# A change to a kernel

A Trainium2 kernel in raw Bass. Each change is traced through the code before it is run; then its result is given, and at the end why.

## The inputs

From the reference program:

~~~python
D_MODEL = 1024
BATCH = 1
SEQ = 256
DEPTH = 2
HEAD_DIM = 64
N_RET = 6
N_NSA = 6
N_KV = 2
HPG = N_NSA // N_KV
N_GM = 4
GM_DIM = 64
RET_W = N_RET * HEAD_DIM
NSA_W = N_NSA * HEAD_DIM
GM_W = N_GM * GM_DIM
MIX_W = RET_W + NSA_W + GM_W
RET_CHUNK = 128
CMP_LEN = 32
CMP_STRIDE = 16
SEL_BLOCK = 64
N_SEL = 16
WINDOW = 512
Q_BLOCK = 128
GM_CHUNK = 128
N_BUCKETS = 32
MAX_DISTANCE = 128
ROPE_THETA = 10000.0
D_FF = -(-8 * D_MODEL // (3 * 256)) * 256
SPLIT_SIZES = (RET_W, RET_W, RET_W, RET_W, NSA_W, 3 * 2 * N_KV * HEAD_DIM, 3 * N_NSA, 2 * GM_W)
IN_W = sum(SPLIT_SIZES)
EPS = 1e-6
BIG = 1e9
NEG = -1e30
N_EVEN = (DEPTH + 1) // 2
N_ODD = DEPTH // 2
HGRN_DIM = D_MODEL // 2
HGRN_HEAD_DIM = 128
HGRN_HEADS = HGRN_DIM // HGRN_HEAD_DIM
HGRN_CHUNK = 64
S5_DIM = D_MODEL - HGRN_DIM
S5_GROUP = 16
S5_GROUPS = S5_DIM // S5_GROUP
S5_STATE = 64
S5_DT_MIN = 1e-3
S5_DT_MAX = 1e-1
EVEN_IN = 4 * HGRN_DIM + S5_DIM
MLA_HEADS = 8
MLA_Q_RANK = 384
MLA_KV_RANK = 256
CONV_W = 3
def setup_inputs(seed=0):
    out = dict(first_inputs(seed))
    for name, value in second_inputs(seed + 1).items():
        if name != "x":
            out[name + "_2"] = value
    return out
def setup_inputs(seed=0):
    import zlib
    import numpy as np
    out = dict(_drawn_inputs(seed))
    spreads = {}
    factors = {'nsa_q_gain': 8.0,
     'nsa_k_gain': 8.0,
     'gm_b': 5.1,
     'norm_mix_g_2': 3.899,
     'norm_ffn_g_2': 3.883,
     'final_norm_g_2': 8.285,
     'hgrn_norm_g_2': 8.0,
     's5_a_re_2': 64.0,
     's5_a_im_2': 47.624,
     's5_log_dt_2': 50.2,
     's5_b_re_2': 64.0,
     's5_b_im_2': 64.0,
     's5_c_re_2': 64.0,
     's5_c_im_2': 64.0,
     's5_b_glu_2': 25.153,
     'mla_q_norm_g_2': 8.0,
     'mla_kv_norm_g_2': 8.0,
     'ffn_conv_b_2': 5.701}
    for name, (base, spread) in spreads.items():
        noise = np.random.default_rng([zlib.crc32(name.encode()), seed]).standard_normal(out[name].shape)
        drawn = base * np.exp(spread * noise) if base else spread * noise
        out[name] = __import__('jax').numpy.asarray(drawn.astype(out[name].dtype))
    for name, factor in factors.items():
        out[name] = (out[name] * factor).astype(out[name].dtype)
    return out
~~~

## The kernel

This version passes the check below. Parts that the changes do not touch are left out, as marked.

~~~python
from contextlib import ExitStack
import numpy as np
import concourse.bass as bass
from concourse import mybir
F32 = mybir.dt.float32
F32R = mybir.dt.float32r
I32 = mybir.dt.int32
ALU = mybir.AluOpType
ACT = mybir.ActivationFunctionType
AX_X = mybir.AxisListType.X
P = 128
T = 256
NT = T // P
D = 1024
KC = D // P
DEPTH = 2
HD = 64
NH = 6
HPG = 3
RET_W = NH * HD
IN_W = 3218
O_RQ, O_RK, O_RV, O_RG = 0, RET_W, 2 * RET_W, 3 * RET_W
O_NQ = 4 * RET_W
O_KV = O_NQ + RET_W
O_NG = O_KV + 768
O_GM = O_NG + 18
GM_W = 256
NCMP = 15
# ... lines 29 to 31 left out
FSTEP = 2
# ... lines 33 to 37 left out
NBUCKET = 32
LINE = 512
HG = 4
HC = 64
# ... lines 42 to 45 left out
MQ, MKV, MR, MN, MV = 384, 256, 64, 128, 128
# ... lines 47 to 53 left out
def shape_constants():
    f = np.float32
    p = np.arange(P)
    ident = np.eye(P, dtype=f)
    triu = (p[:, None] <= p[None, :]).astype(f)
    tri64 = np.concatenate([triu[:HC, :HC], triu[:HC, :HC]], 0)
    causal = np.zeros((P, T), f)
# ... lines 61 to 64 left out
    rope = np.stack([np.cos(ang), np.sin(ang)], 1).astype(f)
    rope = rope.reshape(NT, P, 2, half).transpose(1, 0, 2, 3)
# ... lines 67 to 69 left out
    decay = dec[:, :P, :].transpose(1, 0, 2).astype(f)
# ... lines 71 to 75 left out
    onehot = np.zeros((NBUCKET + 1, LINE), f)
# ... lines 77 to 79 left out
    cmask = (tok[:, None] >= cend[None]).astype(f).reshape(NT, P, NCMP).transpose(1, 0, 2)
    gmask = (((p // 16) % 2)[:, None] == np.arange(2)[None]).astype(f)
    freq = (f(10000.0) ** (-np.arange(0, MR, 2, dtype=f) / f(MR))).astype(f)
    return {
        "const_ident": ident, "const_triu": triu, "const_tri64": tri64, "const_causal": causal,
        "const_rope": rope, "const_decay": decay, "const_onehot": onehot, "const_cmask": cmask,
        "const_gmask": gmask, "const_freq": np.tile(freq[None], (P, 1)),
# ... lines 87 to 89 left out
        self.own, self.others = {}, {}
    def made(self, sem):
        self.own[sem.name] = self.own.get(sem.name, 0) + 1
        return self.own[sem.name]
    def next(self, sem, n=1):
        self.others[sem.name] = self.others.get(sem.name, 0) + n
        return self.others[sem.name]
# ... lines 97 to 99 left out
    def turn(self):
        return self.free[self.n % len(self.free)], self.n // len(self.free)
    def fill(self, name):
        self.at[name] = self.n
        self.n += 1
        return self.bank(name)
    def bank(self, name):
        return self.t[:, self.at[name] % len(self.full), :]
    def fills(self, name):
        return self.full[self.at[name] % len(self.full)], 1
    def filled(self, name):
        return self.full[self.at[name] % len(self.full)], self.at[name] // len(self.full) + 1
    def frees(self, name):
        return self.free[self.at[name] % len(self.free)], 1
    def freed(self, name):
        return self.free[self.at[name] % len(self.free)], self.at[name] // len(self.free) + 1
# ... lines 116 to 152 left out
def build(nc, a, out):
    ctx = ExitStack()
    with ctx:
        def sb(name, shape, dt=F32):
            return ctx.enter_context(nc.sbuf_tensor(name, shape, dt))
        def sem(name):
            return ctx.enter_context(nc.semaphore(name))
        bias_line = nc.dram_tensor("bias_line", [NH, P, LINE], F32, kind="Internal")
        x = sb("x", [P, NT, D])
        rows = sb("rows", [P, NT, D])
        hTh = sb("hTh", [P, KC, T], F32R)
        hTl = sb("hTl", [P, KC, T], F32R)
        NRAW, NPAIR, PIECE = 3, 3, 2048
        wraw = sb("wraw", [P, NRAW, PIECE])
        wpair = sb("wpair", [P, NPAIR, 2, PIECE], F32R)
        ident = sb("ident", [P, P])
        triu = sb("triu", [P, P])
        tri64 = sb("tri64", [P, HC])
        causal = sb("causal", [P, T])
        rope = sb("rope", [P, NT, 2, HD // 2])
        cmask = sb("cmask", [P, NT, NCMP])
        gmask = sb("gmask", [P, 2])
        freq = sb("freq", [P, MR // 2])
        NVEC = 97
        vecs = sb("vecs", [P, 3, NVEC])
# ... lines 178 to 183 stand in the diff
        sg = sb("sg", [P, 4, T])
        stage = sg[:].rearrange("p (b k) n -> p b (k n)", b=2)
        lbt = sb("lbt", [P, 16])
# ... lines 187 to 193 stand in the diff
                self.at = 0
            def __call__(self, pattern=None, n=0, rows=P, **dims):
                v = arena[0:rows, self.at:self.at + n]
                self.at += n
                assert self.at <= ARENA, self.at
# ... lines 199 to 201 left out
        decay = c1("p (h n) -> p h n", NH * T, h=NH)
        bias = c1("p (h n) -> p h n", NH * 3 * P, h=NH)
        peT = c1("p (j k) -> p j k", 2 * DEPTH * CMP_LEN, rows=HD, j=2 * DEPTH)
        gains = c1("p (l k d) -> p l k d", DEPTH * 4 * HD, l=DEPTH, k=4)
        gmws = c1("p (l g n) -> p l g n", DEPTH * 4 * P, l=DEPTH, g=4)
        cw2 = c1("p (j n) -> p j n", DEPTH * 2 * HD, rows=HD, j=2 * DEPTH)
# ... lines 208 to 216 left out
        onehot, line = blocks[0:NBUCKET + 1, 0:LINE], blocks[0:NH, LINE:2 * LINE]
# ... lines 218 to 224 left out
        vn = c1("p (t n) -> p t n", NT * GM_W, t=NT)
# ... lines 226 to 242 left out
        qTe = c2("p (h n) -> p h n", HG * T, h=HG)
# ... lines 244 to 261 left out
        zT = kk.rearrange("p t h n -> p (t h n)").rearrange("p (h n) -> p h n", h=4)
# ... lines 263 to 290 left out
        fg = c3(None, D)
        accum = ctx.enter_context(nc.psum_tensor("accum", [P, 4, COLS], F32))
        work = ctx.enter_context(nc.psum_tensor("work", [P, 4, COLS], F32))
        acc = Banks(accum, [sem(f"acc_full{i}") for i in range(4)], [sem(f"acc_free{i}") for i in range(4)])
        wk = Banks(work, [sem(f"work_full{i}") for i in range(4)], [sem(f"work_free{i}") for i in range(4)])
# ... lines 296 to 326 left out
        for g in range(5):
            if g in (2, 3):
                panel(("even", g), a["even_w_in_2"][0], D, (g * COLS, (g + 1) * COLS))
            else:
                for q in range(2):
                    c = g * COLS + q * T
                    piece((("even", g), q), a["even_w_in_2"][0][:, c:c + T].rearrange("(c p) n -> p c n", p=P), PIECE, c=KC)
        panel("glu", a["s5_w_glu_2"][0], SD, (0, SD))
        ODD_COLS = [(0, 512), (512, 704)]
        for g in range(2):
            panel(("out", 2, g), a["even_w_out_2"][0], D, OUT_COLS[g])
            panel(("out", 3, g), a["odd_w_out_2"][0], D, OUT_COLS[g])
            panel(("odd", g), a["odd_w_in_2"][0], D, ODD_COLS[g])
        for q in range(4):
# ... lines 341 to 347 stand in the diff
          head_sums head_scale nsa_rows nsa_turned blocks_ready blocks_read gelu_ready
          h1_ready kc_raw kc_rows kTc_ready scores_ready probs_ready probsT_ready pv_done
          cmp_scores cmp_exp cmp_probs cmp_turned gates_ready gm_rows silu_ready mixed
# ... lines 351 to 353 left out
          scanned states_ready s5_z glu_tanh z_gated
          odd_ready odd_rows odd_T qrope_rows qrope_T
# ... lines 356 to 365 stand in the diff
        vec(V_FFN, 16, a["ffn_norm"].rearrange("l (c p) -> (l c) p", p=P))
        vec(V_MIX2, 16, a["norm_mix_g_2"].rearrange("l (c p) -> (l c) p", p=P))
# ... lines 368 to 373 left out
        vec(V_GMB, 8, a["gm_b"].rearrange("l g p -> (l g) p"))
        vec(V_HG, 4, a["hgrn_norm_g_2"].rearrange("l (c p) -> (l c) p", p=P))
# ... lines 376 to 390 stand in the diff
        P2 += [(prm[:, 0, :], pview("s5_a_re_2")), (prm[:, 1, :], pview("s5_a_im_2"))]
        for g in range(2):
            P2.append((prm[64 * g:64 * g + 64, 2, :],
                       a["s5_log_dt_2"][0].rearrange("(i g) -> g i", g=2)[g].partition_broadcast(64)))
        block = ctx.enter_context(nc.Block())
        @block.tensor
        def _(pe):
            ln, own = Counts(), S["pe_chain"]
            mm = nc.tensor.matmul
            tr = nc.tensor.transpose
            def turn_rows(n, src, blocks):
                for t in range(NT):
                    for q in range(blocks // 4):
                        pe.wait_ge(*wk.turn())
                        b = wk.fill(("T", n, t, q))
                        for k in range(4):
                            c = (4 * q + k) * P
                            i = tr(b[:, k * P:(k + 1) * P], src[:, t, c:c + P], ident[:])
                        i.then_inc(*wk.fills(("T", n, t, q)))
# ... lines 410 to 420 left out
            def rows_by(name, width):
# ... lines 422 to 426 left out
                for u in range(KC // per):
                    pe.wait_ge(*W.parts((name, u)))
                    w = [m.rearrange("p (c n) -> p c n", c=per) for m in W.pair()]
                    for t in range(NT):
                        for k in range(per):
                            c = u * per + k
                            i = mm3(b[t][:, 0:width], hT_at(c, slice(t * P, (t + 1) * P)), [m[:, k, :] for m in w], c == 0, c == KC - 1)
                        if u == KC // per - 1:
                            i.then_inc(*acc.fills(name + (t,)))
                    if u < KC // per - 1:
                        piece_used(i)
# ... lines 438 to 445 stand in the diff
                    rows_by(("out", l, g), COLS)
            def ffn(n, tag):
                hT_of(n)
                y = []
                for q in range(4):
                    pe.wait_ge(*acc.turn())
                    y.append(acc.fill(("y", tag, q)))
                def gate_up(f):
# ... lines 454 to 456 left out
                    w = [m.rearrange("p (c h n) -> p c h n", c=KC, h=2) for m in W.pair()]
                    for h in range(2):
                        for c in range(KC):
                            i = mm3(b[:, h * T:(h + 1) * T], [m[:, c, h, :] for m in w], hT_at(c, slice(0, T)), c == 0, c == KC - 1)
                    i.then_inc(*wk.fills(("gu", tag, f)))
                    W.used(*wk.filled(("gu", tag, f)))
                def down(s):
# ... lines 464 to 473 stand in the diff
                                if f == FC - 1:
# ... lines 475 to 480 left out
                for s in range(NSTEP):
                    for f in range(FSTEP * s, FSTEP * s + FSTEP):
                        gate_up(f)
                    if s >= 1:
                        down(s - 1)
                down(NSTEP - 1)
            pe.wait_ge(S["params_in"], 16 * len(P1))
            pe.wait_ge(S["setup_ready"], ln.next(S["setup_ready"]))
            for k, n in enumerate((NVEC, 88, 88)):
                pe.wait_ge(*wk.turn())
                b = wk.fill(("vec", k))
                tr(b[:, 0:n], vraw[0:n, k, :], ident[0:n, 0:n]).then_inc(*wk.fills(("vec", k)))
            pe.wait_ge(*wk.turn())
            b = wk.fill(("pe",))
            tr(b[0:HD, 0:P], peraw, ident[:]).then_inc(*wk.fills(("pe",)))
            pe.wait_ge(*wk.turn())
            b = wk.fill(("line",))
            mm(b[0:NH, :], relb[:], onehot, start=True, stop=True).then_inc(*wk.fills(("line",)))
# ... lines 499 to 729 left out
            for n in range(NCH):
# ... lines 731 to 733 left out
                for h in range(HG):
                    dst = o[t][po:po + HC, h * P:(h + 1) * P]
# ... lines 736 to 740 left out
            for q in range(5):
                if q < 4:
                    for k in range(4):
                        pe.wait_ge(*wk.turn())
                        j = wk.n % 4
                        b = wk.fill(("bu", q, j))
# ... lines 747 to 752 stand in the diff
                    pe.wait_ge(*acc.turn())
                    b = acc.fill(("sy", q - 1))
                    for j in range(4):
                        r = slice(32 * j, 32 * j + 32)
                        mm(b[r, 0:T], cT[:, 0, q - 1, r], cz[:, j, :], start=True, stop=False)
                        mm(b[r, 0:T], cT[:, 1, q - 1, r], sz[:, j, :], start=False, stop=False)
                        mm(b[r, 0:T], cT[:, 1, q - 1, r], cw[:, j, :], start=False, stop=False)
                        i = mm(b[r, 0:T], cT[:, 2, q - 1, r], sw[:, j, :], start=False, stop=True)
                    i.then_inc(*acc.fills(("sy", q - 1)))
            pe.wait_ge(*W.load(("glu", 0)))
            w = W.plain().rearrange("p (c n) -> p c n", c=4)
            pe.wait_ge(S["s5_z"], ln.next(S["s5_z"], 4))
            for q in range(2):
                pe.wait_ge(*acc.turn())
                b = acc.fill(("glu", q))
                for k in range(2):
                    for c in range(4):
# ... lines 770 to 782 stand in the diff
            hT_of(("mix", 3))
            for g, (c0, c1_) in enumerate(ODD_COLS):
                rows_by(("odd", g), c1_ - c0)
            pe.wait_ge(S["odd_rows"], ln.next(S["odd_rows"]))
            for t in range(NT):
# ... lines 788 to 796 left out
                tr(b[:, 2 * P:3 * P], kr[:, t, :], ident[:]).then_inc(*wk.fills(("oT", t, 1)))
# ... lines 798 to 884 left out
        def _(act):
            ln, own = Counts(), S["act_chain"]
            fn = nc.scalar.activation
            def norm():
# ... lines 889 to 900 stand in the diff
                    act.wait_ge(*W.loaded(k))
                    if k >= NPAIR:
                        act.wait_ge(*W.emptied(k))
                    fn(W.pair(k)[0], W.source(k), ACT.Copy).then_inc(S["w_high"], 1)
                    highs[0] = k + 1
            def hT_high(n, t, q):
                act.wait_ge(*wk.freed(("T", n, t, q)))
                fn(hTh[:, 4 * q:4 * q + 4, t * P:(t + 1) * P], stage[:, q, :].rearrange("p (k n) -> p k n", k=4), ACT.Copy).then_inc(S["hT_high"], 1)
# ... lines 909 to 913 left out
            def mixed_high(l):
                for t in range(NT):
                    for q in range(2):
                        act.wait_ge(*wk.filled(("T", ("mixed", l), t, q)))
                        b = wk.bank(("T", ("mixed", l), t, q)).rearrange("p (k n) -> p k n", k=4)
                        fn(hTh[:, 4 * q:4 * q + 4, t * P:(t + 1) * P], b, ACT.Copy).then_inc(S["hT_high"], 1)
            def s5_steps(s):
                if s == 2:
                    act.wait_ge(S["s5_params_in"], 16 * len(P2))
# ... lines 923 to 934 left out
            def ffn(n, tag):
                normed_high(n)
                v = vecs[:, tag - 1, :] if tag >= 2 else None
                for s in range(NSTEP):
# ... lines 939 to 942 left out
                    for f in chunks:
# ... lines 944 to 949 left out
                        else:
                            fn(sg[:, f % 4, :], b[:, 0:T], ACT.Identity, scale=v[:, 44 + f:45 + f], bias=v[:, 66 + f:67 + f]).then_inc(S["conv_in"], 1)
# ... lines 952 to 955 left out
                    split_high(1)
                    for f in chunks:
                        act.wait_ge(*wk.freed(("gu", tag, f)))
                        if s >= 2:
                            act.wait_ge(S["down_done"], (NSTEP - 1) * tag + s - 1)
                        fn(hidh[:, f % 4, :], sg[:, f % 4, :], ACT.Copy).then_inc(S["hid_high"], 1)
                    if s:
# ... lines 963 to 983 stand in the diff
                    for t in range(NT):
                        act.wait_ge(*acc.filled(("in", l, g, t)))
                        b = acc.bank(("in", l, g, t))
                        fn(proj[:, t, c0:c1_], b[:, 0:c1_ - c0], ACT.Copy).then_inc(*acc.frees(("in", l, g, t)))
                    if g < 5:
                        split_high(1)
                split_high(1)
                for t in range(NT):
                    for k, dst in enumerate((qTr, kTr)):
                        act.wait_ge(*wk.filled(("rT", l, t, k)))
                        b = wk.bank(("rT", l, t, k))
                        fn(dst[:, :, t * P:(t + 1) * P], b[:, 0:384].rearrange("p (b n) -> p b n", b=3), ACT.Copy).then_inc(*wk.frees(("rT", l, t, k)))
# ... lines 996 to 998 left out
                fn(gate.rearrange("p t h b -> p t (h b)"), proj[:, :, O_NG:O_GM], ACT.Tanh, scale=0.5).then_inc(S["gates_ready"], 1)
                act.wait_ge(S["gates_ready"], ln.made(S["gates_ready"]))
                for j in range(2):
                    act.wait_ge(*wk.filled(("aT", l, j)))
                    b = wk.bank(("aT", l, j))
                    fn(aT[:, j].rearrange("p g n -> p (g n)"), b[0:HD, :], ACT.Copy).then_inc(*wk.frees(("aT", l, j)))
# ... lines 1005 to 1059 left out
            for g in (1, 0, 2, 3, 4):
                if g < 4:
                    split_high(1)
                for q in range(2):
                    act.wait_ge(*acc.filled(("even", g, q)))
                    b = acc.bank(("even", g, q))
                    if g == 1:
                        fn(lf[:, 2 * q:2 * q + 2, :].rearrange("p h n -> p (h n)"), b, ACT.Tanh, scale=0.5).then_inc(*acc.frees(("even", g, q)))
                    elif g in (0, 4):
                        dst = qTe if g == 0 else uT
                        fn(dst[:, 2 * q:2 * q + 2, :].rearrange("p h n -> p (h n)"), b, ACT.Copy).then_inc(*acc.frees(("even", g, q)))
                    else:
                        fn(eg[:, q, (g - 2) * 512:(g - 1) * 512], b, ACT.Copy).then_inc(*acc.frees(("even", g, q)))
# ... lines 1073 to 1082 left out
            fn(bcum, bcum, ACT.Exp, scale=-1.0).then_inc(S["hg_exp"], 1)
# ... lines 1084 to 1086 left out
            for t in range(NT):
                act.wait_ge(*wk.filled(("kkT", t)))
                b = wk.bank(("kkT", t))
                fn(kk[:, t].rearrange("p h n -> p (h n)"), b, ACT.Copy).then_inc(*wk.frees(("kkT", t)))
# ... lines 1091 to 1096 stand in the diff
                act.wait_ge(S["s5_z"], ln.made(S["s5_z"]))
            for q in range(2):
                act.wait_ge(*acc.filled(("glu", q)))
                b = acc.bank(("glu", q))
                for k in range(2):
                    i = fn(qTe[:, 2 * q + k, :], b[:, k * T:(k + 1) * T], ACT.Tanh, scale=0.5, bias=small2[:, 8 + 2 * q + k:9 + 2 * q + k])
                    if k:
                        i.then_inc(*acc.frees(("glu", q)))
                        act.wait_ge(*acc.freed(("glu", q)))
                    else:
                        i.then_inc(own, 1)
# ... lines 1108 to 1119 stand in the diff
            act.wait_ge(S["pos_arg"], ln.next(S["pos_arg"]))
            act.dma_start(fg, a["final_norm_g_2"].partition_broadcast(P)).then_inc(S["mla_in"], 16)
            fn(mang[:, 1], mang[:, 0], ACT.Abs).then_inc(own, 1)
            act.wait_ge(own, ln.made(own))
            fn(mang[:, 2], mang[:, 1], ACT.Sin, scale=-1.0, bias=halfpi[:]).then_inc(own, 1)
# ... lines 1125 to 1129 left out
            for g, (c0, c1_) in enumerate(ODD_COLS):
                for t in range(NT):
                    act.wait_ge(*acc.filled(("odd", g, t)))
                    b = acc.bank(("odd", g, t))
                    fn(oin[:, t, c0:c1_], b[:, 0:c1_ - c0], ACT.Copy).then_inc(*acc.frees(("odd", g, t)))
            for q in range(4):
                act.wait_ge(*acc.filled(("qn", q)))
                b = acc.bank(("qn", q))
                fn(qnT[:, 2 * q:2 * q + 2, :].rearrange("p h n -> p (h n)"), b, ACT.Copy).then_inc(*acc.frees(("qn", q)))
                act.wait_ge(*acc.filled(("qr", q)))
                b = acc.bank(("qr", q))
                fn(qr[:, :, q * P:(q + 1) * P], b[:, 0:T].rearrange("p (t n) -> p t n", t=NT), ACT.Copy).then_inc(*acc.frees(("qr", q)))
# ... lines 1142 to 1174 left out
            for t in range(NT):
                for q in range(2):
                    act.wait_ge(*acc.filled(("mo", t, q)))
                    b = acc.bank(("mo", t, q)).rearrange("p (k n) -> p k n", k=4)
                    fn(hTh[:, 4 * q:4 * q + 4, t * P:(t + 1) * P], b, ACT.Copy).then_inc(S["hT_high"], 1)
# ... lines 1180 to 1184 left out
        def _(pool):
            ln, own = Counts(), S["pool_chain"]
            tt, ts = nc.gpsimd.tensor_tensor, nc.gpsimd.tensor_scalar
# ... lines 1188 to 1191 left out
            nc.gpsimd.memset(relb[NBUCKET:NBUCKET + 1, :], NEG).then_inc(S["setup_ready"], 1)
            pool.wait_ge(S["setup_ready"], ln.made(S["setup_ready"]))
            def inverse_root(parts, c0, n, width, sem_):
                ts(rs[0:parts, c0:c0 + n], ss[0:parts, c0:c0 + n], 1.0 / width, EPS, ALU.mult, ALU.add).then_inc(own, 1)
# ... lines 1196 to 1204 stand in the diff
            def s5_tables():
                K = lambda k: prm[:, k, :]
# ... lines 1207 to 1212 left out
                ts(k1, th, 1.0 / TWO_PI, MAGIC, ALU.mult, ALU.add).then_inc(own, 1)
                pool.wait_ge(own, ln.made(own))
                ts(k1, k1, -MAGIC, None, ALU.add).then_inc(own, 1)
                pool.wait_ge(own, ln.made(own))
                for c in (CW1, CW2, CW3):
                    ts(k2, k1, -c, None, ALU.mult).then_inc(own, 1)
# ... lines 1219 to 1221 left out
                ts(th, th, PI_SAFE, -PI_SAFE, ALU.min, ALU.max).then_inc(S["s5_arg"], 1)
# ... lines 1223 to 1282 left out
                while n < T:
# ... lines 1284 to 1288 left out
                    tt(cosT[:, :, n:2 * n], A, B, ALU.subtract).then_inc(own, 1)
# ... lines 1290 to 1303 left out
                    ts(si, si, 2.0, None, ALU.mult).then_inc(own, 1)
                    pool.wait_ge(own, ln.made(own))
                    tt(co, k1, k2, ALU.subtract).then_inc(own, 1)
                    pool.wait_ge(own, ln.made(own))
                    n *= 2
            for l in range(DEPTH):
                norm()
                heads(4, 20, HD)
                heads(24, 8, HD)
                heads(36, 12, HD)
                heads(32, 2, HD, NCMP)
                norm()
            s5_tables()
            norm()
# ... lines 1318 to 1329 left out
            norm()
            norm()
# ... lines 1332 to 1338 stand in the diff
            v = nc.vector
            tt, ts, stt = v.tensor_tensor, v.tensor_scalar, v.scalar_tensor_tensor
            def over(ap, n):
                return ap.unsqueeze(len(ap.shape)).to_broadcast(list(ap.shape) + [n])
# ... lines 1343 to 1346 left out
            def split_low(n):
                for k in range(lows[0], min(lows[0] + n, len(W.split))):
                    dve.wait_ge(S["w_high"], k + 1)
                    hi, lo = W.pair(k)
                    tt(lo, W.source(k), hi, ALU.subtract).then_inc(S["w_low"], 1)
                    lows[0] = k + 1
            def into_hT(n, gain):
                def low(t, q):
                    c = (slice(None), slice(4 * q, 4 * q + 4), slice(t * P, (t + 1) * P))
                    dve.wait_ge(S["hT_high"], ln.next(S["hT_high"]))
                    tt(hTl[c], stage[:, q, :].rearrange("p (k n) -> p k n", k=4), hTh[c], ALU.subtract).then_inc(S["hT_ready"], 1)
# ... lines 1358 to 1384 left out
                    dve.sem_inc(S["x_ready"], 1)
# ... lines 1386 to 1394 left out
                            dve.sem_inc(S["x_ready"], 1)
# ... lines 1396 to 1419 left out
            def rotate(src, cos, sin, heads, tmp):
# ... lines 1421 to 1426 left out
                tt(lo, tmp[0], tmp[1], ALU.subtract).then_inc(own, 1)
# ... lines 1428 to 1430 left out
            def combine(l, t):
# ... lines 1432 to 1436 left out
                dst = rows[:, t, RET_W:2 * RET_W].rearrange("p (h d) -> p h d", d=HD)
                for br in range(3):
                    dve.wait_ge(*acc.filled(("no", l, t, br)))
                    b = acc.bank(("no", l, t, br))[:, 0:RET_W].rearrange("p (h d) -> p h d", d=HD)
                    o = dst if br == 0 else osum[:, t, :].rearrange("p (h d) -> p h d", d=HD)
                    tt(o, b, over(gate[:, t, :, br], HD), ALU.mult).then_inc(*acc.frees(("no", l, t, br)))
                    dve.wait_ge(*acc.freed(("no", l, t, br)))
                    if br:
# ... lines 1445 to 1450 stand in the diff
                v.tensor_copy(vecs[:, k, 0:n], b[:, 0:n]).then_inc(*wk.frees(("vec", k)))
                dve.wait_ge(*wk.freed(("vec", k)))
            dve.wait_ge(*wk.filled(("pe",)))
# ... lines 1454 to 1461 stand in the diff
            tt(lbt[:, 0:4], l0, lbt[:, 8:12], ALU.subtract).then_inc(own, 1)
            dve.wait_ge(own, ln.made(own))
            tt(lbt[:, 4:8], l1, lbt[:, 8:12], ALU.subtract).then_inc(S["lb_arg"], 1)
# ... lines 1465 to 1472 left out
            ts(lbt[:, 12:16], lbt[:, 8:12], -0.5, 0.5, ALU.mult, ALU.add).then_inc(own, 1)
            dve.wait_ge(own, ln.made(own))
            tt(lbt[:, 8:12], lbt[:, 8:12], lbt[:, 12:16], ALU.add).then_inc(own, 1)
            dve.wait_ge(own, ln.made(own))
            split_low(NPAIR - 1)
# ... lines 1478 to 1483 stand in the diff
                split_low(6)
                dve.wait_ge(*acc.freed(("in", l, 5, NT - 1)))
# ... lines 1486 to 1500 left out
                for t in range(NT):
                    qv = qn[:, t, :].rearrange("p (q g d) -> p g q d", q=HPG, g=2)
                    src = proj[:, t, O_NQ:O_KV].rearrange("p (g q d) -> p g q d", q=HPG, g=2)
                    tt(qv, src, over(rs[:, 4 + t * NH:4 + (t + 1) * NH].rearrange("p (g q) -> p g q", g=2), HD), ALU.mult).then_inc(own, 1)
# ... lines 1505 to 1529 left out
                for j in range(2):
                    for g in range(2):
                        src = aT[:, j, g, :]
# ... lines 1533 to 1598 left out
                for n in range(NT * NH):
# ... lines 1600 to 1609 left out
                    if n == 1:
                        dve.wait_ge(*acc.filled(("gm", l)))
                        g_ = acc.bank(("gm", l)).rearrange("p (g t n) -> p g t n", g=4, t=NT)
                        for g in range(4):
                            dst = rows[:, :, 2 * RET_W + g * HD:2 * RET_W + (g + 1) * HD]
# ... lines 1615 to 1734 left out
            for q in range(4):
# ... lines 1736 to 1752 left out
                tt(C, C, E_, ALU.subtract).then_inc(own, 1)
                made = [ln.made(own) for _ in range(2)]
                for m, w, z in ((0, A, B), (1, C, E_)):
                    dve.wait_ge(own, made[m])
                    for j in range(4):
# ... lines 1758 to 1784 stand in the diff
            v.tensor_copy(mst[:, 48:50], posi[:]).then_inc(own, 1)
            dve.wait_ge(own, ln.made(own))
            for t in range(NT):
                ts(mang[:, 0, t, :], freq[:], mst[:, 48 + t:49 + t], None, ALU.mult).then_inc(own, 1)
                dve.wait_ge(own, ln.made(own))
            ts(mang[:, 1], mang[:, 0], 1.0 / TWO_PI, MAGIC, ALU.mult, ALU.add).then_inc(own, 1)
            dve.wait_ge(own, ln.made(own))
            ts(mang[:, 1], mang[:, 1], -MAGIC, None, ALU.add).then_inc(own, 1)
            dve.wait_ge(own, ln.made(own))
            for c in (CW1, CW2, CW3):
                stt(mang[:, 0], mang[:, 1], -c, mang[:, 0], ALU.mult, ALU.add).then_inc(own, 1)
                dve.wait_ge(own, ln.made(own))
            ts(mang[:, 0], mang[:, 0], PI_SAFE, -PI_SAFE, ALU.min, ALU.max).then_inc(S["pos_arg"], 1)
# ... lines 1798 to 1839 left out
            for n in range(NT * MH + 1):
                if n < NT * MH:
# ... lines 1842 to 1847 left out
                    stt(s_, b, MQK ** -0.5, causal[:, T - K:T], ALU.mult, ALU.add).then_inc(*wk.frees(("ms", n)))
                    dve.wait_ge(*wk.freed(("ms", n)))
                    v.tensor_reduce(mst[:, n:n + 1], s_, AX_X, ALU.max, negate=True).then_inc(S["m_scores"], 1)
                if n >= 1:
# ... lines 1852 to 1856 left out
                    ts(mp[:, m % 4, 0:K], mp[:, m % 4, 0:K], mst[:, 32 + m:33 + m], None, ALU.mult).then_inc(S["m_norm"], 1)
                if n in (6, 8, 10):
                    split_low(1)
            for t in range(NT):
                for q in range(2):
                    c = (slice(None), slice(4 * q, 4 * q + 4), slice(t * P, (t + 1) * P))
                    b = acc.bank(("mo", t, q)).rearrange("p (k n) -> p k n", k=4)
                    dve.wait_ge(S["hT_high"], ln.next(S["hT_high"]))
                    tt(hTl[c], b, hTh[c], ALU.subtract).then_inc(*acc.frees(("mo", t, q)))
# ... lines 1866 to 1876 stand in the diff
            sp.dma_start(x[:], xv).then_inc(S["x_in"], 16)
            for k, (name, slot, _, _) in enumerate(W.pieces):
# ... lines 1879 to 1881 left out
                for dst, src in loads:
                    sp.dma_start(dst(wraw[:, slot, 0:n]), src).then_inc(W.landed[slot], 16)
            ov = out.rearrange("b (t p) d -> p (b t) d", p=P)
            for t in range(NT):
                sp.wait_ge(S["out_rows"], t + 1)
                sp.dma_start(ov[:, t, :], rows[:, t, :]).then_inc(S["stored"], 16)
# ... lines 1888 to 1909 left out
~~~

## The check

Each version is built for the chip and then run in the instruction-level simulator with its race detector on. The run must end, and the outputs must be finite and agree with the reference within bounds. A version can fail by a data race, a semaphore race, a deadlock, NaN or inf, wrong values, a read of memory that it has not written, or a refusal by the build. The simulator fills memory that was never written with NaN and refuses most reads of bytes that still belong to an earlier tile. The race detector takes semaphore waits and drains, with what follows from them, as order. Queue order serves between TensorE's matmuls and transposes, except in the row-tile case below; on another engine it does not order a compute instruction's write after an earlier compute instruction's read, whatever the distance. It also counts as data races, when nothing orders them, two engines on one PSUM bank and 32-partition quadrant, reads included; two matmuls from different row tiles of one tiling mode into one bank and quadrant; and two Pool instructions in which different Q7 cores both read or both write the same 16 partitions, the cores being counted from each operand's start partition. A wait on an engine's compute instruction covers its earlier compute instructions. Most reads of SBUF or PSUM bytes last written under another tensor's name are refused, padding included.

## Change 1, to the kernel above

~~~diff
--- before.py
+++ after.py
@@ -178,6 +178,7 @@
         V_ATTN, V_FFN, V_MIX2, V_FFN2, V_MQ, V_MKV, V_GLU, V_SD, V_LB, V_GMB, V_HG = 0, 16, 32, 48, 64, 67, 69, 73, 77, 85, 93
         relb = sb("relb", [NBUCKET + 1, NH])
         mhalf = sb("mhalf", [P, 64])
+        diag = sb("diag", [P, NT, P])
         halfpi = sb("halfpi", [P, 1])
         ss = sb("ss", [P, 64])
         rs = sb("rs", [P, 64])
@@ -187,7 +188,7 @@
         posi = sb("posi", [P, NT], I32)
         hidh = sb("hidh", [P, 4, T], F32R)
         hidl = sb("hidl", [P, 4, T], F32R)
-        ARENA = 22144
+        ARENA = 21888
         arena = sb("arena", [P, ARENA])
         class Carve:
             def __init__(self):
@@ -341,7 +342,7 @@
             panel(("uq", q), a["mla_w_uq_2"][0], MQ, (q * 384, (q + 1) * 384))
         for q in range(2):
             panel(("ukv", q), a["mla_w_ukv_2"][0], MKV, (q * 1024, (q + 1) * 1024))
-        names = """x_in params_in setup_ready vec_ready consts2_in s5_params_in line_ready line_out bias_in mla_in
+        names = """x_in params_in tables_in setup_ready vec_ready consts2_in s5_params_in line_ready line_out bias_in mla_in
           pe_chain act_chain dve_chain pool_chain
           x_ready norm_sums norm_scale normed hT_high hT_ready w_high w_low piece_used
           proj_ready rotated turned_ret decayed ret_mixed
@@ -356,10 +357,10 @@
           m_scores m_probs m_norm m_probsT m_pv pos_ready pos_arg pos_trig out_rows stored""".split()
         S = {n: sem(n) for n in names}
         W = Weights(wraw, wpair, [sem(f"raw_in{i}") for i in range(NRAW)], S["w_low"], man)
-        P1 = [(ident[:], a["const_ident"]), (triu[:], a["const_triu"]), (tri64[:], a["const_tri64"]),
-              (causal[:], a["const_causal"]), (rope[:], a["const_rope"]), (cmask[:], a["const_cmask"]),
-              (gmask[:], a["const_gmask"]), (freq[:], a["const_freq"]),
-              (onehot, a["const_onehot"]), (relb[0:NBUCKET, :], a["rel_bias"])]
+        P1 = [(ident[:], a["const_ident"]), (onehot, a["const_onehot"]), (relb[0:NBUCKET, :], a["rel_bias"])]
+        TABLES = [(rope[:], a["const_rope"]),
+                  (triu[:], a["const_triu"]), (tri64[:], a["const_tri64"]), (causal[:], a["const_causal"]), (cmask[:], a["const_cmask"]),
+                  (gmask[:], a["const_gmask"]), (freq[:], a["const_freq"])]
         def vec(at, n, src, slot=0):
             P1.append((vraw[at:at + n, slot, :], src))
         vec(V_ATTN, 16, a["attn_norm"].rearrange("l (c p) -> (l c) p", p=P))
@@ -376,15 +377,15 @@
         for l in range(DEPTH):
             vec(0, 66, a["ffn_conv_w_2"][l].rearrange("w (c p) -> (w c) p", p=P), 1 + l)
             vec(66, 22, a["ffn_conv_b_2"][l:l + 1].rearrange("l (c p) -> (l c) p", p=P), 1 + l)
-        peraw = rows[:, 0, 0:HD]
+        peraw = vn[:, 0, 0:HD]
         P1.append((peraw, a["cmp_pe"].rearrange("l j k d -> (l j k) d")))
-        P1.append((gains[:, :, 0, :].rearrange("p l d -> p l d"), a["nsa_q_gain"].partition_broadcast(P)))
+        TABLES.append((gains[:, :, 0, :].rearrange("p l d -> p l d"), a["nsa_q_gain"].partition_broadcast(P)))
         for l in range(DEPTH):
-            P1.append((gains[:, l, 1:4, :], a["nsa_k_gain"][l].partition_broadcast(P)))
-            P1.append((gmws[:, l, :, :], a["gm_ws"][l].rearrange("g t s -> t g s")))
-            P1.append((cw2[:, 2 * l:2 * l + 2, :], a["cmp_w2"][l].rearrange("j d h -> d j h")))
-        P1.append((decay, a["const_decay"]))
-        P1.append((posi[:], a["positions_2"].rearrange("b (t p) -> p (b t)", p=P)))
+            TABLES.append((gains[:, l, 1:4, :], a["nsa_k_gain"][l].partition_broadcast(P)))
+            TABLES.append((gmws[:, l, :, :], a["gm_ws"][l].rearrange("g t s -> t g s")))
+            TABLES.append((cw2[:, 2 * l:2 * l + 2, :], a["cmp_w2"][l].rearrange("j d h -> d j h")))
+        TABLES.append((decay, a["const_decay"]))
+        TABLES.append((posi[:], a["positions_2"].rearrange("b (t p) -> p (b t)", p=P)))
         pview = lambda n: a[n][0].rearrange("(i g) p -> (g p) i", g=2)
         P2 = [(braw[r], a[n][0].rearrange("(i g) p h -> (g p) i h", g=2)) for r, n in enumerate(("s5_b_re_2", "s5_b_im_2"))]
         P2 += [(craw[r], a[n][0].rearrange("(i g) h p -> (g h) i p", i=4)) for r, n in enumerate(("s5_c_re_2", "s5_c_im_2"))]
@@ -438,8 +439,15 @@
                     else:
                         W.used(*acc.filled(name + (NT - 1,)))
             def hT_of(n):
-                pe.wait_ge(S["normed"], ln.next(S["normed"]))
-                turn_rows(n, rows, KC)
+                for t in range(NT):
+                    pe.wait_ge(S["normed"], ln.next(S["normed"]))
+                    for q in range(KC // 4):
+                        pe.wait_ge(*wk.turn())
+                        b = wk.fill(("T", n, t, q))
+                        for k in range(4):
+                            c = (4 * q + k) * P
+                            i = mm(b[:, k * P:(k + 1) * P], x[:, t, c:c + P], diag[:, t, :], start=True, stop=True)
+                        i.then_inc(*wk.fills(("T", n, t, q)))
                 pe.wait_ge(S["hT_ready"], ln.next(S["hT_ready"], 4))
             def out_product(l):
                 for g in range(2):
@@ -464,10 +472,10 @@
                     pe.wait_ge(*W.parts(("dn", tag, s)))
                     w = [m.rearrange("p (c n) -> p c n", c=FSTEP) for m in W.pair()]
                     pe.wait_ge(S["hid_ready"], ln.next(S["hid_ready"], FSTEP))
-                    for k in range(FSTEP):
-                        f = FSTEP * s + k
-                        for t in range(NT):
-                            x_ = slice(t * P, (t + 1) * P)
+                    for t in range(NT):
+                        x_ = slice(t * P, (t + 1) * P)
+                        for k in range(FSTEP):
+                            f = FSTEP * s + k
                             for h in range(2):
                                 i = mm3(y[2 * t + h], (hidh[:, f % 4, x_], hidl[:, f % 4, x_]), [m[:, k, h * COLS:(h + 1) * COLS] for m in w],
                                         f == 0, f == FC - 1)
@@ -747,6 +755,14 @@
                         r = slice(32 * j, 32 * j + 32)
                         mm(b[:, 0:T], bbT[r, 0, q, :], uT[r, q, :], start=True, stop=True, tile_position=(32 * j, 0))
                         mm(b[:, T:2 * T], bbT[r, 1, q, :], uT[r, q, :], start=True, stop=True, tile_position=(32 * j, 0)).then_inc(*wk.fills(("bu", q, j)))
+                if q == 2:
+                    pe.wait_ge(S["mixed"], ln.next(S["mixed"]))
+                    for t in range(NT):
+                        pe.wait_ge(*wk.turn())
+                        b = wk.fill(("eT", t))
+                        for h in range(HG):
+                            i = tr(b[:, h * P:(h + 1) * P], rows[:, t, h * P:(h + 1) * P], ident[:])
+                        i.then_inc(*wk.fills(("eT", t)))
                 if q:
                     cz, sz, cw, sw = turns[(q - 1) % 2]
                     pe.wait_ge(S["states_ready"], ln.next(S["states_ready"]))
@@ -770,13 +786,6 @@
                         i = mm(b[:, k * T:(k + 1) * T], w[:, c, (2 * q + k) * P:(2 * q + k + 1) * P], zT[:, c, :], start=(c == 0), stop=(c == 3))
                 i.then_inc(*acc.fills(("glu", q)))
             W.release(*acc.filled(("glu", 1)))
-            pe.wait_ge(S["mixed"], ln.next(S["mixed"]))
-            for t in range(NT):
-                pe.wait_ge(*wk.turn())
-                b = wk.fill(("eT", t))
-                for h in range(HG):
-                    i = tr(b[:, h * P:(h + 1) * P], rows[:, t, h * P:(h + 1) * P], ident[:])
-                i.then_inc(*wk.fills(("eT", t)))
             pe.wait_ge(S["hT_ready"], ln.next(S["hT_ready"], 4))
             out_product(2)
             ffn(("ffn", 2), 2)
@@ -889,12 +898,6 @@
                 for t in range(NT):
                     act.wait_ge(S["x_ready"], ln.next(S["x_ready"]))
                     fn(rows[:, t, :], x[:, t, :], ACT.Square, accum_out=ss[:, t:t + 1]).then_inc(S["norm_sums"], 1)
-                    act.wait_ge(S["norm_sums"], ln.made(S["norm_sums"]))
-                act.wait_ge(S["norm_scale"], ln.next(S["norm_scale"]))
-                fn(rows[:, 0, :], x[:, 0, :], ACT.Copy, scale=rs[:, 0:1]).then_inc(own, 1)
-                act.wait_ge(own, ln.made(own))
-                fn(rows[:, 1, :], x[:, 1, :], ACT.Copy, scale=rs[:, 1:2]).then_inc(S["normed"], 1)
-                act.wait_ge(S["normed"], ln.made(S["normed"]))
             highs = [0]
             def split_high(n):
                 for k in range(highs[0], min(highs[0] + n, len(W.split))):
@@ -963,21 +966,26 @@
                         split_high(1)
             for dst, src in P1:
                 act.dma_start(dst, src, allow_slow_non_contiguous=True).then_inc(S["params_in"], 16)
+            for dst, src in TABLES:
+                act.dma_start(dst, src, allow_slow_non_contiguous=True).then_inc(S["tables_in"], 16)
+            norm()
+            split_high(NPAIR - 1)
             act.wait_ge(*wk.filled(("line",)))
             b = wk.bank(("line",))
             fn(line, b[0:NH, :], ACT.Copy).then_inc(*wk.frees(("line",)))
             act.wait_ge(*wk.freed(("line",)))
             act.dma_start(bias_line.ap(), line.unsqueeze(1).to_broadcast([NH, P, LINE])).then_inc(S["line_out"], 16)
-            act.wait_ge(S["line_out"], 16)
-            for h in range(NH):
-                act.dma_start(bias[:, h, :], bass.AP(bias_line, h * P * LINE + P - 1, [[LINE - 1, P], [1, 3 * P]])).then_inc(S["bias_in"], 16)
-            split_high(NPAIR - 1)
             act.wait_ge(S["lb_arg"], ln.next(S["lb_arg"]))
             fn(lbt[:, 0:8], lbt[:, 0:8], ACT.Exp).then_inc(S["lb_exp"], 1)
             act.wait_ge(S["lb_exp"], ln.made(S["lb_exp"]))
             for l in range(DEPTH):
-                norm()
+                if l:
+                    norm()
                 normed_high(("mix", l))
+                if l == 0:
+                    act.wait_ge(S["line_out"], 16)
+                    for h in range(NH):
+                        act.dma_start(bias[:, h, :], bass.AP(bias_line, h * P * LINE + P - 1, [[LINE - 1, P], [1, 3 * P]])).then_inc(S["bias_in"], 16)
                 for g, (c0, c1_) in enumerate(IN_COLS):
                     if g < 5:
                         split_high(1)
@@ -1091,6 +1099,9 @@
             act.wait_ge(*acc.freed(("even", 3, 1)))
             fn(eg[:, :, 512:1024], eg[:, :, 512:1024], ACT.Silu).then_inc(S["silu_ready"], 1)
             act.wait_ge(S["silu_ready"], ln.made(S["silu_ready"]))
+            for t in range(NT):
+                act.wait_ge(*wk.freed(("eT", t)))
+                fn(hTh[:, 0:4, t * P:(t + 1) * P], stage[:, t, :].rearrange("p (k n) -> p k n", k=4), ACT.Copy).then_inc(S["hT_high"], 1)
             for q in range(4):
                 act.wait_ge(*acc.freed(("sy", q)))
                 fn(zT[:, q, :], uT[:, q, :], ACT.Gelu_apprx_tanh).then_inc(S["s5_z"], 1)
@@ -1108,12 +1119,9 @@
                         act.wait_ge(own, ln.made(own))
                 act.sem_inc(S["glu_tanh"], 1)
             split_high(1)
-            for t in range(NT):
-                act.wait_ge(*wk.freed(("eT", t)))
-                fn(hTh[:, 0:4, t * P:(t + 1) * P], stage[:, t, :].rearrange("p (k n) -> p k n", k=4), ACT.Copy).then_inc(S["hT_high"], 1)
             for q in range(2):
                 act.wait_ge(S["z_gated"], ln.next(S["z_gated"]))
-                fn(hTh[:, 4 + 2 * q:6 + 2 * q, :], zT[:, 2 * q:2 * q + 2, :], ACT.Copy).then_inc(S["hT_high"], 1)
+                fn(hTh[:, 4 + 2 * q:6 + 2 * q, :], zT[:, 2 * q:2 * q + 2, :], ACT.Copy, scale=0.5).then_inc(S["hT_high"], 1)
             split_high(3)
             norm()
             ffn(("ffn", 2), 2)
@@ -1196,9 +1204,12 @@
                 pool.wait_ge(own, ln.made(own))
                 tt(rs[0:parts, c0:c0 + n], rs[0:parts, c0:c0 + n], mhalf[0:parts, 0:n], ALU.pow).then_inc(sem_, 1)
                 pool.wait_ge(sem_, ln.made(sem_))
-            def norm():
-                pool.wait_ge(S["norm_sums"], ln.next(S["norm_sums"], 2))
-                inverse_root(P, 0, NT, D, S["norm_scale"])
+            def norm(last=False):
+                for t in range(NT):
+                    pool.wait_ge(S["norm_sums"], ln.next(S["norm_sums"]))
+                    inverse_root(P, t, 1, D, S["norm_scale"])
+                    if not last:
+                        ts(diag[:, t, :], ident[:], rs[:, t:t + 1], None, ALU.mult).then_inc(S["normed"], 1)
             def heads(c0, n, width, parts=P):
                 pool.wait_ge(S["head_sums"], ln.next(S["head_sums"]))
                 inverse_root(parts, c0, n, width, S["head_scale"])
@@ -1332,7 +1343,7 @@
             heads(4, 2, MQ)
             heads(6, 2, MKV)
             norm()
-            norm()
+            norm(last=True)
         @block.vector
         def _(dve):
             ln, own = Counts(), S["dve_chain"]
@@ -1445,6 +1456,8 @@
                         to = S["mixed"] if t and br == 2 else own
                         tt(dst, dst, o, ALU.add).then_inc(to, 1)
                         dve.wait_ge(to, ln.made(to))
+            dve.wait_ge(S["x_in"], 16)
+            dve.sem_inc(S["x_ready"], NT)
             for k, n in enumerate((NVEC, 88, 88)):
                 dve.wait_ge(*wk.filled(("vec", k)))
                 b = wk.bank(("vec", k))
@@ -1454,8 +1467,6 @@
             b = wk.bank(("pe",))
             v.tensor_copy(peT[:].rearrange("p j k -> p (j k)"), b[0:HD, 0:P]).then_inc(*wk.frees(("pe",)))
             dve.wait_ge(*wk.freed(("pe",)))
-            dve.wait_ge(S["x_in"], 16)
-            dve.sem_inc(S["x_ready"], 2)
             l0, l1 = vecs[:, 0, V_LB:V_LB + 4], vecs[:, 0, V_LB + 4:V_LB + 8]
             tt(lbt[:, 8:12], l0, l1, ALU.max).then_inc(own, 1)
             dve.wait_ge(own, ln.made(own))
@@ -1478,6 +1489,8 @@
             for l in range(DEPTH):
                 into_hT(("mix", l), V_ATTN + KC * l)
                 split_low(5)
+                if l == 0:
+                    dve.wait_ge(S["tables_in"], 16 * len(TABLES))
                 dve.wait_ge(*acc.freed(("in", l, 1, NT - 1)))
                 rotate(proj[:, :, 0:2 * RET_W].rearrange("p t (h d) -> p t h d", d=HD), rope[:, :, 0, :], rope[:, :, 1, :], 2 * NH, rtmp)
                 dve.sem_inc(S["rotated"], 1)
@@ -1758,27 +1771,27 @@
                         f = mag[:, 4 * q + j:4 * q + j + 1].to_broadcast([P, T])
                         i = v.tensor_tensor_scan(z[:, j, :], f, w[:, j, :], 0.0, ALU.mult, ALU.add)
                 i.then_inc(S["scanned"], 1)
+                if q == 2:
+                    for t in range(NT):
+                        dve.wait_ge(*wk.filled(("eT", t)))
+                        b = wk.bank(("eT", t)).rearrange("p (k n) -> p k n", k=4)
+                        tt(stage[:, t, :].rearrange("p (k n) -> p k n", k=4), b, over(vecs[:, 0, V_HG:V_HG + 4], P), ALU.mult).then_inc(*wk.frees(("eT", t)))
+                if q == 3:
+                    for t in range(NT):
+                        c = (slice(None), slice(0, 4), slice(t * P, (t + 1) * P))
+                        dve.wait_ge(S["hT_high"], ln.next(S["hT_high"]))
+                        tt(hTl[c], stage[:, t, :].rearrange("p (k n) -> p k n", k=4), hTh[c], ALU.subtract).then_inc(S["hT_ready"], 1)
+                        dve.wait_ge(S["hT_ready"], ln.made(S["hT_ready"]))
             s5_rows(2)
             s5_rows(3)
-            for t in range(NT):
-                dve.wait_ge(*wk.filled(("eT", t)))
-                b = wk.bank(("eT", t)).rearrange("p (k n) -> p k n", k=4)
-                tt(stage[:, t, :].rearrange("p (k n) -> p k n", k=4), b, over(vecs[:, 0, V_HG:V_HG + 4], P), ALU.mult).then_inc(*wk.frees(("eT", t)))
-            for t in range(NT):
-                c = (slice(None), slice(0, 4), slice(t * P, (t + 1) * P))
-                dve.wait_ge(S["hT_high"], ln.next(S["hT_high"]))
-                tt(hTl[c], stage[:, t, :].rearrange("p (k n) -> p k n", k=4), hTh[c], ALU.subtract).then_inc(S["hT_ready"], 1)
-                dve.wait_ge(S["hT_ready"], ln.made(S["hT_ready"]))
             for q in range(2):
                 dve.wait_ge(S["glu_tanh"], ln.next(S["glu_tanh"]))
                 h = slice(2 * q, 2 * q + 2)
-                ts(qTe[:, h], qTe[:, h], 0.5, 0.5, ALU.mult, ALU.add).then_inc(own, 1)
-                dve.wait_ge(own, ln.made(own))
-                tt(zT[:, h], zT[:, h], qTe[:, h], ALU.mult).then_inc(S["z_gated"], 1)
+                stt(zT[:, h], qTe[:, h], 1.0, zT[:, h], ALU.add, ALU.mult).then_inc(S["z_gated"], 1)
             for q in range(2):
                 h, c = slice(2 * q, 2 * q + 2), slice(4 + 2 * q, 6 + 2 * q)
                 dve.wait_ge(S["hT_high"], ln.next(S["hT_high"]))
-                tt(hTl[:, c, :], zT[:, h], hTh[:, c, :], ALU.subtract).then_inc(S["hT_ready"], 1)
+                stt(hTl[:, c, :], zT[:, h], 0.5, hTh[:, c, :], ALU.mult, ALU.subtract).then_inc(S["hT_ready"], 1)
                 dve.wait_ge(S["hT_ready"], ln.made(S["hT_ready"]))
             split_low(4)
             add_mix(2)
@@ -1866,11 +1879,10 @@
             split_low(3)
             add_mix(3)
             ffn(("ffn", 3), 3, V_FFN2 + KC)
-            dve.wait_ge(S["normed"], ln.next(S["normed"], 9))
             dve.wait_ge(S["mla_in"], 16)
             for t in range(NT):
-                tt(rows[:, t, :], rows[:, t, :], fg, ALU.mult).then_inc(S["out_rows"], 1)
-                dve.wait_ge(S["out_rows"], ln.made(S["out_rows"]))
+                dve.wait_ge(S["norm_scale"], NT * 2 * 2 * DEPTH + t + 1)
+                stt(rows[:, t, :], x[:, t, :], rs[:, t:t + 1], fg, ALU.mult, ALU.mult).then_inc(S["out_rows"], 1)
         @block.sync
         def _(sp):
             xv = a["x"].rearrange("b (t p) d -> p (b t) d", p=P)
~~~

### Trace

1. Hunks in order.
- `diag` [P, NT, P] is added (1024 bytes a partition); `ARENA` drops by 256 floats (1024 bytes).
- Semaphore `tables_in` is new. `P1` keeps ident, onehot, relb, the vec rows and peraw; the rest goes to `TABLES`. `peraw` moves from `rows` to `vn`.
- PE `hT_of` replaces transposes of `rows` by matmuls of `x` against `diag`, with one `normed` wait per t.
- `down` swaps its t and k loops.
- `eT` transposes move into the S5 loop at q == 2.
- ACT `norm` keeps only the Squares; the first norm moves before the `line` copy; the `bias` loads move after `normed_high`; the high copies for `eT` move before the Gelus; the z copy takes scale 0.5.
- Pool `norm` goes per t and writes `diag`.
- DVE raises `x_ready` earlier, waits on `tables_in` at l == 0, handles `eT` at q == 2 and 3, fuses the gate, and does the final scaling.

2. Space. `diag` adds NT*P*4 = 1024 bytes and the arena loses 256*4 = 1024, so the total is level. Whether the carves fit 21888 depends on left-out lines guarded by `assert self.at <= ARENA`; nothing printed shows an excess.

3. Matmul in `hT_of`. `mm(b[:, k*P:(k+1)*P], x[:, t, c:c+P], diag[:, t, :], start=True, stop=True)` has K = 128 tokens and M = 128 features. The output is x transposed, times rs per token, which is the intended value. Four starts in one bank clear bits only, each product is one complete matmul with start and stop, and the column ranges are disjoint, so no product is lost. Both operands are fp32 in SBUF and the output is one 2 KiB bank.

4. Counts. Pool raises `normed` once per t, so 2 per norm, and PE takes `ln.next` once per t. `norm_scale` also rises 2 per norm. The old final wait was for 9 `normed`, so nine norms exist; eight precede the last and give 16. DVE waits for `NT*2*2*DEPTH + t + 1` = 17 and 18. The last norm makes no `diag`, and PE makes no `hT_of` for it. These agree.

5. Does Pool overwrite `rs` or `diag` under a reader? For t = 0, `ts(diag[:, 0, :], ...)` is followed by `inverse_root` for t = 1, which writes column 1 and waits on its own increments; those waits cover the diag instruction. The next norm's `norm_sums` comes after Square, after `x_ready`, after DVE consumed the product that PE made from hT. PE completes matmuls in program order, so its reads of `diag` are finished too.

6. Who writes `ident` before Pool's new read? The new line is `ts(diag[:, t, :], ident[:], rs[:, t:t + 1], None, ALU.mult)`. `ident` is filled by the first `act.dma_start` of `P1`, which raises `params_in` on completion. The printed waiter is PE: `pe.wait_ge(S["params_in"], 16 * len(P1))`. Does Pool inherit that? Pool's route at the first norm is: `pool.wait_ge(S["norm_sums"], 1)`, from ACT's Square on t = 0; ACT waits `x_ready` 1; DVE raises it by `dve.sem_inc(S["x_ready"], NT)`, now directly after `dve.wait_ge(S["x_in"], 16)`. `x_in` comes from SP's load of `x`. No link in this chain passes PE or `params_in`.

7. Was there such a link before? Yes: the removed DVE lines raised `x_ready` only after `wk.filled(("vec", k))` and `("pe",)`, which PE fills after its `params_in` wait. The hunk lifts the increment above those. Does ACT's issue order help? ACT issues the `P1` DMAs, then `TABLES`, then calls `norm()`, but issuing is not completion: the Trainium skill's DMA page says the data has landed only once the full semaphore increment has arrived, and a DMA on SP's queue says nothing about one on ACT's.

8. Could Pool wait elsewhere? Its printed setup is the relb memset and `pool.wait_ge(S["setup_ready"], ln.made(...))`, its own increment. Lines 1188 to 1191 are left out and are not guessed at. PE waits on `params_in` and on `setup_ready` separately, so the printed code does not show `setup_ready` standing for the loads. The following `inverse_root` waits are `own` and `norm_scale`, all Pool's. On the printed lines the DMA write of `ident` and Pool's read are unordered.

9. Moved tables. DVE waits `tables_in` for all of `16 * len(TABLES)` before `rotate`, the first printed read of `rope`; gains, `cmask` and `causal` come later on DVE. PE's printed setup uses ident, onehot and relb, all still in `P1`. Later PE and Pool reads lie partly in left-out lines. No printed early read appears.

10. Early Square and `peraw`. Square now writes `rows` while PE may still transpose `peraw`, but `peraw` lies in `vn`, so these are different bytes. Square's `rows` are later overwritten by DVE only after the `norm_sums`, `normed` and PE chain.

11. `eT` at q == 2. Two extra `wk` fills shift the bank by 2, and `j = wk.n % 4` follows it, so row tile j still matches bank j, and all four j occur at q = 3. DVE frees `eT` after the q = 2 scan, before its q = 3 work, so the reused banks come free. ACT's high copy waits `wk.freed(("eT", t))`; DVE at q == 3 waits `hT_high`, which also covers its own `stage` writes. Where `mixed` is raised is left out.

12. Gate and tail. (tanh + 1)*z, halved in the high copy by `scale=0.5` and in the low by `0.5, ALU.mult, ALU.subtract`, equals the old product. The final `stt` has three SBUF operands and waits `norm_scale` and `mla_in`; SP waits `out_rows`. In `down`, every y bank still starts at f == 0 and ends at FC - 1.

13. Weighing. The arithmetic, counts and bank turns close. What remains is step 6: the lifted `x_ready` removes the only printed order between the `ident` load and Pool's first `diag`. It lacks an order on every schedule, whatever the timing, so the detector should report it at the first norm. A Pool wait hidden in lines 1188 to 1191 would overturn this. The forecast is a data race on `ident`.

Verdict before the run: it fails with a data race (chance of passing: 24 in 100).

### Result

The version failed with a data race.

~~~text
RaceCondition: Single-core race (core 0)
READ(ident) without proper synchronization with prior op WRITE(ident) that updates params_in to 16, but this READ only waited on params_in >= 0. The prior op is SDMA packets on HWDGE queue of Activation (qActDynamicHW) engines 0,1,2,3,4,5,6,7,8,9,10,11,12,13,14,15 (#0 on engine 0).
Prior Instruction I-8787 : ACT DMACopy out=[dt.float32@ident_set:[[128, 128], [1, 128]]] in=[dt.float32@const_ident_set:[[128, 128], [1, 128]]] queue=qActDynamicHW mode=Copy oob_is_err=True cce_op=AluOpType.bypass single_packet=False ant_dge_precooked=True  update:S[params_in]+=16
Current Instruction I-10610 :  PL TensorScalarPtr wait:S[norm_scale]>=1 out=[dt.float32@diag_set:[[256, 128], [1, 128]]] in=[dt.float32@ident_set:[[128, 128], [1, 128]], dt.float32@rs_set:[[64, 128], [1, 1]]] op0=AluOpType.mult reverse0=False op1=AluOpType.bypass reverse1=False apply_transpose=False is_tensor_scalar_addr=False is_scalar_tensor_tensor=False is_tensor_tensor_scan=False negate_second_output=False  update:S[normed]++1
~~~

## Trying a fix

Steps 6 to 8 already found this fault. The message's WRITE(ident) is the ACT DMA I-8787, which raises `params_in` to 16; its READ(ident) is Pool's `diag` multiply I-10610, waiting on `norm_scale` >= 1 and, for the load, only on `params_in` >= 0. Pool needs its own full `params_in` wait.

~~~diff
--- before.py
+++ after.py
@@ -1200,4 +1200,5 @@
             nc.gpsimd.memset(relb[NBUCKET:NBUCKET + 1, :], NEG).then_inc(S["setup_ready"], 1)
             pool.wait_ge(S["setup_ready"], ln.made(S["setup_ready"]))
+            pool.wait_ge(S["params_in"], 16 * len(P1))
             def inverse_root(parts, c0, n, width, sem_):
                 ts(rs[0:parts, c0:c0 + n], ss[0:parts, c0:c0 + n], 1.0 / width, EPS, ALU.mult, ALU.add).then_inc(own, 1)
~~~

The wait asks for the full sum of all `P1` loads, so the `ident` bytes have landed before Pool's first `diag`, and every later `diag` follows in Pool's program. It stands after the `relb` memset that PE awaits, and the printed ACT code issues these loads before `norm()`, so no cycle appears. No count or space changes. The remaining risk is a second fault hidden behind this one, in the moved tables, `peraw` in `vn`, or the earlier use of `stage` at q == 2. Chance of passing: 82 in 100.

The patched version failed with a data race.

~~~text
RaceCondition: Single-core race (core 0)
WRITE(arena) without proper synchronization with prior op READ(arena) which is PE instruction #4740, but this WRITE is only synchronized with PE instructions through #4735.
Prior Instruction I-5332 :  PE Matmult out=[dt.float32@accum_set+1792:[[2048, 128], [1, 256]]] in=[dt.float32@arena_set+16384:[[21888, 128], [1, 256]], dt.float32@wraw_set+384:[[6144, 128], [1, 128]]] start_tensor_calc=True stop_tensor_calc=False tile_size=(128, 128) tile_position=(0, 0) 
[cut]
~~~

### A second try, on top of the first

The first fault is gone; the `params_in` wait exposed another that it hid. PE #4740 reads `arena` and `wraw` at +384, and writes `accum` at +1792 (bank 3, column 256) with start set: the glu product at q = 1, k = 1, c = 0, reading `zT[:, 0, :]`. Each q has 8 matmuls, so #4735 ends q = 0. The text is cut before the writer; by these counts it is likely DVE's first `stt(zT[:, h], ...)`, which waits only for `glu_tanh` of q = 0, while glu 1 still reads every c of `zT`. Formerly DVE's `eT` waits stood here, and PE filled `eT` after glu 1; moving `eT` to q == 2 removed that order. DVE must wait for glu 1's fill before its first in-place write. The second gate needs nothing more.

~~~diff
--- before.py
+++ after.py
@@ -1786,4 +1786,5 @@
             s5_rows(2)
             s5_rows(3)
+            dve.wait_ge(*acc.filled(("glu", 1)))
             for q in range(2):
                 dve.wait_ge(S["glu_tanh"], ln.next(S["glu_tanh"]))
~~~

The fill of ("glu", 1) rides on PE's last glu matmul, so its count covers every read of `zT` by both products. PE reaches it from `s5_z` and free banks alone, never from `z_gated`, so no cycle arises; ACT already waits on the same pair. Later fills of that bank come after the counted one in PE order, so no semaphore race follows. A third hidden fault in the moved `eT` or the tail remains possible. Chance of passing: 82 in 100.

The patched version passed the check.

The passing run confirms both waits together; the first hunk alone failed, the second was not run alone, and the patched version was not run on a chip. They cure both races, and the cut writer was inferred from the printed counts. The first wait gives up the overlap of Pool's first norm with the other `P1` loads. A separate semaphore for the `ident` load, with PE's wait adjusted to match, should keep it. "from `s5_z` and free banks alone" is false: PE also waits `pe.wait_ge(*W.load(("glu", 0)))`, whose chain lies partly in left-out lines; that the run ended shows no cycle through it.

## Why change 1 failed

Two rules decide the two faults. For the load, the Trainium skill's DMA page says that data has landed only at the full completion count; issue order does not replace it. Before the change Pool's `norm` did not read `ident`, and `x_ready` came after DVE's waits on the `vec` and `pe` banks, which PE fills after `params_in`.

For `zT`, a write in place must come after the last read by another engine, and a wait on one product's result covers PE only up to that product. DVE's wait on `eT`, filled after both `glu` products, used to supply the rest.

A chip could read a stale `ident` and build a wrong `diag`. The load is issued early, but nothing in the failing version ensures that it has landed.

The trace in hindsight. Steps 6 and 7 decided the first fault: no link from `x_in` to Pool passes `params_in`. Step 8's doubt about unseen Pool lines is settled by the first run.

Step 13 is false in "What remains is step 6". The moved `eT` block also carried an order, and step 12 checked only the arithmetic of the gate, not who still reads `zT` when DVE overwrites it. The patched version needed a wait there too. Step 4's 16, 17 and 18 recount correctly. Steps 2, 9 and 11 leaned on left-out lines.

To carry over. When a change moves an increment or a block earlier, list what each wait it used to follow or carry protected, and check that each newly read DMA-loaded buffer has its load's full completion count in the reader's own wait chain.
